# A change to a kernel

A Trainium2 kernel in raw Bass. Each change is traced through the code before it is run; then its result is given, and at the end why.

## The inputs

From the reference program:

~~~python
D_MODEL = 1024
BATCH = 1
SEQ = 1024
DEPTH = 1
MLA_HEADS = 8
QK_NOPE_DIM = 128
QK_ROPE_DIM = 64
V_HEAD_DIM = 128
Q_LORA_RANK = 384
KV_LORA_RANK = 256
MLA_WIDTH = MLA_HEADS * V_HEAD_DIM
QK_HEAD_DIM = QK_NOPE_DIM + QK_ROPE_DIM
ROPE_THETA = 10000.0
ATTN_BLOCK = 128
SSM_HEAD_DIM = 64
SSM_HEADS = 16
SSM_WIDTH = SSM_HEADS * SSM_HEAD_DIM
SSM_GROUPS = 2
SSM_STATE = 128
CONV_WIDTH = 4
CHUNK = 128
CONV_CH = SSM_WIDTH + 2 * SSM_GROUPS * SSM_STATE
MIX_WIDTH = MLA_WIDTH + SSM_WIDTH
IN_SPLITS = (Q_LORA_RANK, KV_LORA_RANK + QK_ROPE_DIM, MLA_WIDTH, CONV_CH, SSM_HEADS, SSM_WIDTH)
IN_WIDTH = sum(IN_SPLITS)
DEEPNORM_ALPHA = (2.0 * DEPTH) ** 0.25
DEEPNORM_BETA = (8.0 * DEPTH) ** -0.25
RMS_EPS = 1e-6
LN_EPS = 1e-5
kernel_name = "hybrid_mla_ssd_parallel_heads_deepnorm_adaln"
_drawn_inputs = setup_inputs
def setup_inputs(seed: int = 0) -> dict:
    key = jax.random.key(seed)
    ks = jax.random.split(key, 20)
    f32 = jnp.float32
    n = lambda k, shape, s: jax.random.normal(k, shape, f32) * s
    L = DEPTH
    dt0 = jnp.exp(jax.random.uniform(ks[12], (L, SSM_HEADS), f32, math.log(1e-3), math.log(1e-1)))
    return {
        "x": jax.random.normal(ks[0], (BATCH, SEQ, D_MODEL), f32),
        "c": jax.random.normal(ks[1], (BATCH, D_MODEL), f32),
        "positions": jnp.broadcast_to(jnp.arange(SEQ, dtype=jnp.int32), (BATCH, SEQ)),
        "w_ada": n(ks[2], (L, D_MODEL, 3 * D_MODEL), 0.5 * D_MODEL ** -0.5),
        "b_ada": n(ks[3], (L, 3 * D_MODEL), 0.02),
        "w_in": n(ks[4], (L, D_MODEL, IN_WIDTH), D_MODEL ** -0.5),
        "q_norm_g": 1.0 + n(ks[5], (L, Q_LORA_RANK), 0.05),
        "w_qb": n(ks[6], (L, Q_LORA_RANK, MLA_HEADS * QK_HEAD_DIM), Q_LORA_RANK ** -0.5),
        "kv_norm_g": 1.0 + n(ks[7], (L, KV_LORA_RANK), 0.05),
        "w_kvb": n(ks[8], (L, KV_LORA_RANK, MLA_HEADS * (QK_NOPE_DIM + V_HEAD_DIM)), KV_LORA_RANK ** -0.5),
        "conv_w": n(ks[9], (L, CONV_WIDTH, CONV_CH), CONV_WIDTH ** -0.5),
        "conv_b": n(ks[10], (L, CONV_CH), 0.02),
        "dt_bias": dt0 + jnp.log(-jnp.expm1(-dt0)),
        "a_log": jnp.log(jax.random.uniform(ks[13], (L, SSM_HEADS), f32, 1.0, 16.0)),
        "d_skip": 1.0 + n(ks[14], (L, SSM_HEADS), 0.1),
        "ssm_norm_g": 1.0 + n(ks[15], (L, SSM_WIDTH), 0.05),
        "w_out": n(ks[16], (L, MIX_WIDTH, D_MODEL), DEEPNORM_BETA * MIX_WIDTH ** -0.5),
        "ln_g": 1.0 + n(ks[17], (L, D_MODEL), 0.05),
        "ln_b": n(ks[18], (L, D_MODEL), 0.02),
    }
def setup_inputs(seed=0):
    import zlib
    import numpy as np
    out = dict(_drawn_inputs(seed))
    spreads = {}
    factors = {'b_ada': 5.685,
     'q_norm_g': 8.0,
     'w_qb': 4.023,
     'kv_norm_g': 8.0,
     'conv_b': 8.0,
     'd_skip': 5.303,
     'ssm_norm_g': 6.446,
     'ln_b': 2.909}
    for name, (base, spread) in spreads.items():
        noise = np.random.default_rng([zlib.crc32(name.encode()), seed]).standard_normal(out[name].shape)
        drawn = base * np.exp(spread * noise) if base else spread * noise
        out[name] = __import__('jax').numpy.asarray(drawn.astype(out[name].dtype))
    for name, factor in factors.items():
        out[name] = (out[name] * factor).astype(out[name].dtype)
    return out
~~~

## The kernel

This version passes the check below. Parts that the changes do not touch are left out, as marked.

~~~python
from contextlib import ExitStack
import numpy as np
import concourse.bass as bass
from concourse import mybir
F32 = mybir.dt.float32
F32R = mybir.dt.float32r
I32 = mybir.dt.int32
ALU = mybir.AluOpType
ACT = mybir.ActivationFunctionType
AX = mybir.AxisListType
P = 128
D = 1024
S = 1024
KT = D // P
HB = 512
NHALF = S // HB
HEADS = 8
ROPE = 64
QW = 192
QLT = 3
KLT = 2
LAT = QLT + KLT
SSM_H = 16
NST = 8
CONVT = 12
TAPS = 4
CHUNKS = S // P
W_KV_ROPE = 640
W_ZATT = 704
W_XBC = 1728
W_DT = 3264
W_ZSSM = 3280
Z_ATT0 = 5
Z_SSM0 = 13
C_CONVW, C_CONVB, C_QG, C_KVG, C_SG, NVEC = 24, 72, 84, 87, 89, 97
ALPHA = 2.0 ** 0.25
RMS_EPS = 1e-6
LN_EPS = 1e-5
SCALE = 192.0 ** -0.5
NEG = -1.0e30
MAGIC = 12582912.0
# ... lines 42 to 44 left out
RT = 4
RING = 4
TURNED = (0, 1, 2, 3, 4, 6, 8, 10)
DT0, AC0 = 64, 96
B0 = 64
R_HI, R_LO, R_SEL, NROPEC = 4, 5, 6, 14
def build_layer(nc, x, c, pos, w_ada, b_ada, w_in, qg, w_qb, kvg, w_kvb, conv_w, conv_b, dt_bias,
                a_log, d_skip, ssmg, w_out, ln_g, ln_b, ropec, out):
    scr = nc.dram_tensor("proj_scratch", [21, P, S], F32).ap()
    scy = nc.dram_tensor("ssm_scratch", [NST, P, S], F32).ap()
    scg = nc.dram_tensor("ssm_gated_scratch", [NST, P, S], F32).ap()
    sco = nc.dram_tensor("attn_scratch", [HEADS, P, S], F32).ap()
    ctx = ExitStack()
    with ctx:
        def at(offset, spec):
            made = []
            for name, shape, dt in spec:
                made.append(nc.alloc_sbuf_tensor_at(name, shape, dt, offset=offset))
                offset += -(-int(np.prod(shape[1:])) * 4 // 32) * 32
            return made, offset
        def sem(name):
            return ctx.enter_context(nc.semaphore(name))
# ... lines 67 to 102 left out
            (f"vl{i}", [P, CHUNKS, P], F32R)])[0] for i in range(2)]
        (rl, pth, ptl, prob, zs, ob), ta_at = at(reg_b + 56 * 1024, [
            ("rl", [P, 2, S], F32), ("pth", [P, CHUNKS, HB], F32R), ("ptl", [P, CHUNKS, HB], F32R),
            ("prob", [P, 2, S], F32), ("zs", [P, S], F32), ("ob", [P, S], F32)])
        (ta, tb, sqa, vt), e = at(ta_at, [("ta", [P, S], F32), ("tb", [P, S], F32), ("sqa", [P, 2, S], F32), ("vt", [P, S], F32)])
        assert e <= top
        MX, OW = HB * 4, D * 4
        slot_at = [reg_a + q * 2 * (MX + OW) for q in range(3)] + [reg_b]
        raw_at = [reg_b + 2 * (MX + OW), reg_b + 3 * (MX + OW), reg_a + 40 * 1024, reg_a + 40 * 1024 + MX + OW]
        mxh, mxl, owh, owl = zip(*[at(o, [(f"mxh{q}", [P, HB], F32R), (f"mxl{q}", [P, HB], F32R), (f"owh{q}", [P, D], F32R),
                                          (f"owl{q}", [P, D], F32R)])[0] for q, o in enumerate(slot_at)])
        mxr, owr = zip(*[at(o, [(f"mxr{q}", [P, HB], F32), (f"owr{q}", [P, D], F32)])[0] for q, o in enumerate(raw_at)])
        (rs,), _ = at(ta_at, [("rs", [P, 2, S], F32)])
        (res, lgb, lbb, yn, bns), e = at(reg_b + 28 * 1024, [
            ("res", [P, CHUNKS, D], F32), ("lgb", [P, D], F32), ("lbb", [P, D], F32), ("yn", [P, RT, D], F32),
            ("bns", [P, CHUNKS, 24], F32)])
        assert e <= ta_at
        bank = [ctx.enter_context(nc.psum_tensor(f"bank{i}", [P, 2, HB], F32)) for i in range(4)]
        def bk(i):
            return bank[i // 2][:, i % 2, :]
        FIRST = (2, 3, 0, 1, 4, 5, 6, 7, 8, 9)
        def unit_at(u, h):
            return FIRST.index(u) if isinstance(h, int) and h == 0 else u
        def unit_bank(u, h):
            if isinstance(h, int) and h == 0:
                return bk(4 + FIRST.index(u) % 4)
            return bk(6) if u in (1, 3) else bk(7)
        HW_PART = (slice(0, 768), slice(768, 1280))
        c_in = sem("c_in")
        vec_in = sem("vec_in")
        small_in = sem("small_in")
        x_in = [sem(f"x_in{k}") for k in range(KT)]
        ada_in = [sem(f"ada_in{q}") for q in range(4)]
        colv_mm = sem("colv_mm")
        colv_ready = sem("colv_ready")
        gate_in = sem("gate_in")
        gate_acc = sem("gate_acc")
        gate_mm = sem("gate_mm")
        gate_ready = sem("gate_ready")
        consts = sem("consts")
        eps_ready = sem("eps_ready")
        ada_acc = sem("ada_acc")
        xt_ready = sem("xt_ready")
        uf_ready = sem("uf_ready")
        u_split = sem("u_split")
        u_split_last = sem("u_split_last")
        mod_mm = sem("mod_mm")
        w_in_sem = [sem("w_raw_in0"), sem("w_raw_in1")]
        w_hi = sem("w_hi")
        w_split = sem("w_split")
        proj_ready = sem("proj_ready")
        proj_evac = sem("proj_evac")
        dt_v = sem("dt_v")
# ... lines 156 to 202 left out
        hp_hi = sem("hp_hi")
        hp_evac = sem("hp_evac")
        qr_swapped = sem("qr_swapped")
        qr_sum = sem("qr_sum")
# ... lines 207 to 215 left out
        pv_ready = sem("pv_ready")
        o_ready = sem("o_ready")
        o_out = sem("o_out")
        z_in = sem("z_in")
# ... lines 220 to 249 left out
            def __init__(self, eng, s):
                self.eng, self.s, self.n, self.base = eng, s, 0, 0
            def link(self, ins):
                ins.then_inc(self.s, 1)
                self.n += 1
                self.eng.wait_ge(self.s, self.base + self.n)
            def loop(self, i, per):
                self.start, self.per = self.n, per
                self.base, self.n = self.start + per * i, 0
            def end(self, count):
                assert self.n == self.per, (self.n, self.per)
                self.base, self.n = 0, self.start + self.per * count
        def shift_right(pool, s):
            pool.wait_ge(gain_ready, s + 1)
            pool.tensor_tensor(yn[:, s % RT, HB:D], yn[:, s % RT, HB:D], lbb[:, HB:D], ALU.add).then_inc(y_final_pool, 1)
        def dt_columns(w):
            return w[:, 0, :, ROPE:P].rearrange("p k (r h) -> p k r h", h=16)
        def u_low(eng, k):
            eng.wait_ge(uf_ready, k + 1)
            return eng.tensor_tensor(ul[:, k, :], uf[:, k % 2, :], uh[:, k, :].bitcast(F32), ALU.subtract)
        def rope_sum(eng, h):
            eng.wait_ge(qr_swapped, 32 * h + 32)
            eng.tensor_tensor(ta[:], ta[:], tb[:], ALU.add).then_inc(qr_sum, 1)
        def rope_low(eng, b, h):
            qr = hd[b][4]
            eng.wait_ge(qr_hi, h + 1)
            eng.tensor_tensor(qr[64:128, :], ta[64:128, :], qr[64:128, :].bitcast(F32),
                              ALU.subtract).then_inc(qr_ready, 1)
        w3 = w_in[0].rearrange("(k p) n -> p k n", p=P)
        @block.sync
        def _(sp):
            sp.dma_start(ccol[:], c[0].rearrange("(p t) -> p t", t=KT)).then_inc(c_in, 16)
            def vectors():
                for dst, src in (
                    (vrow[0:24], b_ada[0].rearrange("(t p) -> t p", p=P)),
                    (vrow[24:72], conv_w[0].rearrange("k (j p) -> (k j) p", p=P)),
                    (vrow[72:84], conv_b[0].rearrange("(t p) -> t p", p=P)),
                    (vrow[84:87], qg[0].rearrange("(t p) -> t p", p=P)),
                    (vrow[87:89], kvg[0].rearrange("(t p) -> t p", p=P)),
                    (vrow[89:97], ssmg[0].rearrange("(t p) -> t p", p=P)),
                ):
                    sp.dma_start(dst, src).then_inc(vec_in, 16)
            def small_inputs():
                for dst, src in (
                    (gate_b[:], b_ada[0, 2 * D:3 * D].partition_broadcast(P)),
                    (dsr[:], d_skip[0].partition_broadcast(P)),
                    (rcst[:], ropec),
                    *[(dst[o:o + 16], src[0].rearrange("(h a) -> h a", a=1))
                      for dst, src in ((dtb, dt_bias), (alg, a_log)) for o in range(DT0, P, 16)],
                ):
                    sp.dma_start(dst, src).then_inc(small_in, 16)
# ... lines 301 to 316 left out
            def address(v):
                return v if isinstance(v, int) else sp.snap(v)
            def load_tile(p, col, wait):
                src = w3[:, :, bass.ds(address(col), P)]
                if wait is not None:
                    sp.wait_ge(w_split, wait)
                sp.dma_start(wraw[:, p], src).then_inc(w_in_sem[p], 16)
            def store_z(tile, p, i):
                dst = scr[bass.ds(address(i), 1)]
                sp.wait_ge(proj_evac, tile)
                sp.dma_start(dst, ost[:, p, :]).then_inc(z_out[p], 16)
            def store_y(i):
                col = address(i * P)
                sp.wait_ge(y_evac, 4 * i + 4)
                sp.dma_start(scy[:, :, bass.ds(col, P)].rearrange("j p l -> p j l"), xd[:]).then_inc(y_out, 16)
# ... lines 332 to 372 left out
            def latent(t):
                sp.wait_ge(w_split, 33 + t if t < 2 else 34)
                if t >= 2:
                    sp.wait_ge(lat_split, t - 1)
                sp.dma_start(wraw[:, t % 2], scr[t].rearrange("p (k n) -> p k n", n=P)).then_inc(lat_in[t % 2], 16)
# ... lines 378 to 393 left out
            def swap_q(h):
                sp.wait_ge(hp_evac, 2 if isinstance(h, int) and h == 0 else 10 * h + 4)
                sp.dma_start(tb[0:64], ta[64:128]).then_inc(qr_swapped, 16)
                sp.dma_start(tb[64:128], ta[0:64]).then_inc(qr_swapped, 16)
            swap_q(0)
            def mixed_and_weights(n):
                q, half, kt = n % RING, n // 16, n % 16
                if n >= RING:
                    sp.wait_ge(e_split, 2 * (n - RING) + 2)
                sp.dma_start(owr[q][:], w_out[0, kt * P:(kt + 1) * P, :]).then_inc(ow_in[q], 16)
                if kt == HEADS - 1:
                    sp.wait_ge(o_out, 16 * HEADS)
                src = sco[kt] if kt < HEADS else scg[kt - HEADS]
                sp.dma_start(mxr[q][:], src[:, half * HB:(half + 1) * HB]).then_inc(mx_in[q], 16)
            def head_io(h, fill):
                if fill and not (isinstance(h, int) and h == HEADS - 2):
                    head_weights(h + 2, h + 2)
                z_att, z_ssm, head = address(h + Z_ATT0), address(h + Z_SSM0), address(h)
                if not isinstance(h, int) or h > 0:
                    sp.wait_ge(o_ready, 2 * h)
                sp.dma_start(zs[:], scr[bass.ds(z_att, 1)]).then_inc(z_in, 16)
                if not fill:
# ... lines 416 to 427 left out
                sp.dma_start(scg[bass.ds(head, 1)], rl[:, 1, :]).then_inc(yg_out, 16)
                sp.wait_ge(o_ready, 2 * h + 2)
                sp.dma_start(sco[bass.ds(head, 1)], ob[:]).then_inc(o_out, 16)
            def store_rows(s):
                sp.wait_ge(y_final, s + 1)
                sp.wait_ge(y_final_pool, s + 1)
                sp.dma_start(out[0, s * P:(s + 1) * P, :], yn[:, s % RT, :]).then_inc(done[s % RT], 16)
# ... lines 435 to 454 left out
        def _(pool):
# ... lines 456 to 466 left out
            def split_tile(p, tile, cols=P):
                pool.wait_ge(w_hi, tile + 1)
                pool.tensor_tensor(wl[:, p, :, 0:cols], wraw[:, p, :, 0:cols], wh[:, p, :, 0:cols].bitcast(F32),
                                   ALU.subtract).then_inc(w_split, 1)
# ... lines 471 to 493 left out
            def weights_low(h, part):
                r = HW_PART[part]
                pool.wait_ge(hw_hi, 2 * h + part + 1)
                pool.tensor_tensor(hwl[:, r], hwr[:, r], hwh[:, r].bitcast(F32), ALU.subtract).then_inc(hw_split, 1)
            for t in range(LAT):
                if t == 2:
                    weights_low(0, 0)
                    weights_low(0, 1)
                hi, lo = (v[:, t, :] if t < QLT else w[:, t - QLT, :] for v, w in ((qlh, ckh), (qll, ckl)))
                pool.wait_ge(lat_hi, t + 1)
                pool.tensor_tensor(lo, wraw[:, t % 2].rearrange("p k n -> p (k n)"), hi.bitcast(F32),
                                   ALU.subtract).then_inc(lat_split, 1)
            def ssm_tile(h, g):
                pool.wait_ge(y_in, 16 * h + 16)
                pool.wait_ge(zy_in, 16 * h + 16)
                pool.tensor_tensor(rl[:, 1, :], rl[:, 1, :], rl[:, 0, :], ALU.mult).then_inc(yg_ready, 1)
                pool.wait_ge(yg_ready, h + 1)
                ch.link(pool.tensor_tensor(rl[:, 0, :], rl[:, 1, :], rl[:, 1, :], ALU.mult))
                pool.tensor_tensor(sqa[:, g, :], sqa[:, g, :], rl[:, 0, :], ALU.add).then_inc(sqa_ready, 1)
            def rope_query(b, h):
                rope_sum(pool, h)
                rope_low(pool, b, h)
                pool.wait_ge(qr_ready, h + 1)
            def fold_gate(n):
                pool.wait_ge(ow_in[n % RING], 16 * (n // RING + 1))
                pool.tensor_tensor(owr[n % RING][:], owr[n % RING][:], gate_b[:], ALU.mult).then_inc(ow_gated, 1)
            def beside_head(h, b):
                weights_low(h + 1, 1)
                ssm_tile(h, 0 if not isinstance(h, int) else h // 4)
                rope_query(1 - b, h + 1)
                if not (isinstance(h, int) and h == HEADS - 2):
                    weights_low(h + 2, 0)
            weights_low(1, 0)
# ... lines 527 to 548 left out
        def _(pe):
            def three(dst, ah, al, bh, bl, start, stop):
                pe.matmul(dst, ah, bh, start=start, stop=False)
                pe.matmul(dst, ah, bl, start=False, stop=False)
                return pe.matmul(dst, al, bh, start=False, stop=stop)
            pe.wait_ge(consts, 4)
            def modulation(k):
                pe.wait_ge(ada_acc, k + 1)
                for part in range(2):
                    mm = pe.matmul(bk(6)[:, 2 * k + part:2 * k + part + 1], acc[:, k % 2, part * P:(part + 1) * P],
                                   ones[:, 0:1], start=True, stop=True)
                mm.then_inc(mod_mm, 1)
            def x_transposes(k):
                pe.wait_ge(x_in[k], 16)
                if k >= 1:
                    pe.wait_ge(uf_ready, k)
                for s in range(CHUNKS):
                    m = pe.transpose(bk(4 + s // 4)[:, (s % 4) * P:(s % 4 + 1) * P],
                                     xin[:, s, k * P:(k + 1) * P], ident[:])
                m.then_inc(xt_ready, 1)
            def proj_mm(p, n, k, start, stop, cols=P):
                r = slice(n * HB, (n + 1) * HB)
                return three(bk(2 * p + n)[0:cols], wh[:, p, k, 0:cols], wl[:, p, k, 0:cols],
                             uh[:, k, r], ul[:, k, r], start, stop)
            x_transposes(0)
# ... lines 574 to 576 left out
            for k in range(KT):
# ... lines 578 to 582 left out
                if k < KT - 2:
                    pe.wait_ge(u_split, k + 1)
                else:
                    pe.wait_ge(u_split_last, k - (KT - 3))
                for p in range(2):
# ... lines 588 to 591 left out
            def proj_tile(p, tile):
                pe.wait_ge(w_split, tile + 1)
                for n in range(NHALF):
                    pe.wait_ge(proj_evac, 2 * tile + n - 3)
                    for k in range(KT):
                        mm = proj_mm(p, n, k, k == 0, k == KT - 1)
                    mm.then_inc(proj_ready, 1)
# ... lines 599 to 617 left out
            def proj_part(p, n, part, tile):
# ... lines 619 to 623 left out
                for k, q in steps:
                    a = wl if q == 2 else wh
                    b = ul if q == 1 else uh
                    mm = pe.matmul(bk(2 * p + n), a[:, p, k, :], b[:, k, n * HB:(n + 1) * HB],
                                   start=(k == 0 and q == 0), stop=(k == KT - 1 and q == 2))
                if part == 2:
                    mm.then_inc(proj_ready, 1)
            def acum_rows(r, c):
                if r == 0:
                    pe.wait_ge(bd_ready, c + 1)
                    pe.wait_ge(xdt_ready, c + 1)
                if r >= 2:
                    pe.wait_ge(arg_ready, 4 * c + r - 1)
                for i in range(2):
                    j = 2 * r + i
                    mm = pe.matmul(bk(4 + r % 2)[:, 2 * i * P:2 * (i + 1) * P], selc[:, j:j + 1].to_broadcast([P, P]),
                                   bd[:].rearrange("p q l -> p (q l)"), start=True, stop=True)
                mm.then_inc(acb_ready, 1)
            def y_round(r, c):
                pe.wait_ge(g_ready, 4 * c + r + 1)
                if r >= 2:
                    pe.wait_ge(y_evac, 4 * c + r - 1)
                for i in range(2):
                    j = 2 * r + i
                    d = bk(6 + r % 2)[:, i * 256:(i + 1) * 256]
                    pe.matmul(d, xdt[:, j * P:(j + 1) * P], dec[:, r % 2, i * 256:(i + 1) * 256], start=True, stop=False)
                    mm = pe.matmul(d, state[:, j * P:(j + 1) * P], cts[:, r % 2, i * 256:(i + 1) * 256],
                                   start=False, stop=True)
                mm.then_inc(y_ready, 1)
            def chunk(c, fills):
                parts = iter([(p, n, part) for p in range(2) for n in range(2) for part in range(3)])
                assert sum(fills) == 12
                def fill(count):
                    for _ in range(count):
                        p, n, part = next(parts)
                        proj_part(p, n, part, 2 * c + 18 + p)
# ... lines 660 to 679 left out
                fill(fills[5])
                y_round(2, c)
                fill(fills[6])
                y_round(3, c)
                fill(fills[7])
                if isinstance(c, int) and c == CHUNKS - 1:
                    return
                pe.wait_ge(xdte_ready, c + 1)
                for g in range(2):
                    mm = pe.matmul(bk(4 + g), bdt[:, B0 + g * P:B0 + (g + 1) * P], xdte[:, g * HB:(g + 1) * HB],
                                   start=True, stop=True)
                mm.then_inc(st_ready, 1)
            chunk(0, (5, 1, 1, 1, 1, 1, 1, 1))
            with pe.Fori(1, CHUNKS - 1) as c:
                chunk(c, (2, 2, 1, 2, 2, 1, 1, 1))
            chunk(CHUNKS - 1, (2, 2, 1, 2, 2, 1, 1, 1))
            pe.wait_ge(lat_split, QLT)
            pe.wait_ge(y_evac, 4 * CHUNKS)
            wq = [t[:, 0:768].rearrange("p (k n) -> p k n", n=256) for t in (hwh, hwl)]
            wk = [t[:, 768:1280].rearrange("p (k n) -> p k n", n=256) for t in (hwh, hwl)]
            def head_proj(u, b, h):
                if isinstance(h, int) and h == 0 and u == 4:
                    pe.wait_ge(lat_split, LAT)
                if unit_at(u, h) in (0, 4):
                    pe.wait_ge(hw_split, 2 * h + u // 4 + 1)
                if not (isinstance(h, int) and h == 0):
                    if u != 1:
                        pe.wait_ge(hp_evac, 10 * h + (0, 0, 1, 2, 3, 5, 6, 7, 8, 9)[u])
                    elif not (isinstance(h, int) and h == 1):
                        pe.wait_ge(o_ready, 2 * h - 2)
                elif u >= 4:
                    pe.wait_ge(hp_evac, max(u - 3, 8 if u >= 8 else 0))
                bk7 = unit_bank(u, h)
                n = u % 2
                r = slice(n * HB, (n + 1) * HB)
                if u < 4:
                    m0 = P * (u // 2)
                    for k in range(QLT):
                        mm = three(bk7, wq[0][:, k, m0:m0 + P], wq[1][:, k, m0:m0 + P], qlh[:, k, r], qll[:, k, r],
                                   k == 0, k == QLT - 1)
                elif u < 8:
                    m0 = P * (u // 2 - 2)
                    for k in range(KLT):
                        mm = three(bk7, wk[0][:, k, m0:m0 + P], wk[1][:, k, m0:m0 + P], ckh[:, k, r], ckl[:, k, r],
                                   k == 0, k == KLT - 1)
                else:
                    for j in range(4):
                        t = 4 * (u - 8) + j
                        mm = pe.transpose(bk7[:, j * P:(j + 1) * P], vt[:, t * P:(t + 1) * P], ident[:])
                mm.then_inc(hp_ready, 1)
            def scores(i, b, h):
                qnh, qnl, knh, knl, qr, _, _ = hd[b]
                if i == 0:
                    pe.wait_ge(qr_ready, h + 1)
                    pe.wait_ge(hp_evac, 10 * h + 8)
                first = isinstance(h, int) and h == 0 and i < 2
                if not first:
                    pe.wait_ge(exp_done, 8 * h + i - 1)
                q = slice(i * P, (i + 1) * P)
                end = (i + 1) * P
                for k0 in range(0, end, HB):
                    n = max(256, min(HB, end - k0))
                    d = bank[i % 2][:, k0 // HB, 0:n]
                    k = slice(k0, k0 + n)
                    pe.matmul(d, qnh[:, q], knh[:, k], start=True, stop=False)
                    pe.matmul(d, qnh[:, q], knl[:, k], start=False, stop=False)
                    pe.matmul(d, qnl[:, q], knh[:, k], start=False, stop=False)
                    pe.matmul(d, qr[:, q], krh[:, k], start=False, stop=False)
                    mm = pe.matmul(d, qr[:, q], krl[:, k], start=False, stop=True)
                mm.then_inc(s_ready, 1)
            def turn_probs(i, h):
                pe.wait_ge(p_ready, 8 * h + i + 1)
                for t0 in range(0, i + 1, 4):
                    n = TURNED[i] + t0 // 4
                    if not (isinstance(h, int) and h == 0 and n < 2):
                        pe.wait_ge(pt_split, 12 * h + n - 1)
                    for t in range(t0, min(i + 1, t0 + 4)):
                        mm = pe.transpose(bk(4 + n % 2)[:, (t - t0) * P:(t - t0 + 1) * P],
                                          prob[:, i % 2, t * P:(t + 1) * P], ident[:])
                    mm.then_inc(pt_ready, 1)
            def values(g, b, h, fill):
                vh, vl = hd[b][5:]
                if g == 0:
                    pe.wait_ge(hp_evac, 10 * h + (14 if fill else 10))
                pe.wait_ge(pt_split, 12 * h + (4, 12)[g])
                if not (isinstance(h, int) and h == 0 and g == 0):
                    pe.wait_ge(o_ready, 2 * h + g)
                last = 4 * g + 3
                for t in range(last + 1):
                    c0 = max(0, t - 4 * g) * P
                    mm = three(bk(6)[:, c0:HB], vh[:, t, :], vl[:, t, :], pth[:, t, c0:HB], ptl[:, t, c0:HB],
                               t == 0, t == last)
                mm.then_inc(pv_ready, 1)
            def gated_sum(u):
                if u == 0:
                    pe.wait_ge(sqa_ready, HEADS)
                    pe.wait_ge(hp_evac, 10 * HEADS)
                else:
                    pe.wait_ge(sr_copied, u)
                pe.matmul(bk(7), ones[:], sqa[:, u // 2, (u % 2) * HB:(u % 2 + 1) * HB], start=True,
                          stop=True).then_inc(sr_mm, 1)
            def out_rows(n, s):
                q, half, kt = n % RING, n // 16, n % 16
                if s == 0:
                    pe.wait_ge(e_split, 2 * n + 2)
                if n == 0:
                    for ready, value in (((exp_done, 63),), ((exp_done, 64),), ((pt_split, 96),),
                                         ((o_ready, 16), (sr_copied, 4)))[s]:
                        pe.wait_ge(ready, value)
                if n == 16:
                    pe.wait_ge(res_ready, s + 1)
                rows = slice(s * P, (s + 1) * P)
                for col in range(2):
                    c = slice(col * HB, (col + 1) * HB)
                    mm = three(bk(2 * s + col), mxh[q][:, rows], mxl[q][:, rows], owh[q][:, c], owl[q][:, c],
                               kt == 0, kt == 15)
                if kt == 15:
                    mm.then_inc(bank_done, 1)
                elif s == RT - 1:
                    mm.then_inc(o_mm, 1)
            def head(h, b, fill):
                for i in range(8):
                    if fill:
                        head_proj(i, 1 - b, h + 1)
                    if i + 2 < 8:
                        scores(i + 2, b, h)
                    if i == 4:
                        values(0, b, h, fill)
                    if not fill and i == 7:
                        for n in range(RING):
                            out_rows(n, 0)
                    turn_probs(i, h)
                if fill:
                    head_proj(8, 1 - b, h + 1)
                    scores(0, 1 - b, h + 1)
                    scores(1, 1 - b, h + 1)
                    head_proj(9, 1 - b, h + 1)
                else:
                    for n in range(RING):
                        out_rows(n, 1)
                values(1, b, h, fill)
            for u in FIRST[:8]:
                head_proj(u, 0, 0)
            pe.wait_ge(proj_evac, 68)
            pe.wait_ge(kr_ready, 1)
            scores(0, 0, 0)
            scores(1, 0, 0)
            for u in FIRST[8:]:
                head_proj(u, 0, 0)
            pe.wait_ge(hp_evac, 10)
            head(0, 0, True)
            with pe.Fori(0, 3) as hp:
                head(2 * hp + 1, 1, True)
                head(2 * hp + 2, 0, True)
            head(7, 1, False)
            for s in (2, 3):
                for n in range(RING):
                    if s == 2:
                        gated_sum(n)
                    out_rows(n, s)
            for n in range(RING, 28):
                for s in range(RT):
                    out_rows(n, s)
# ... lines 843 to 846 left out
        def _(act):
# ... lines 848 to 869 left out
            def high(p, arrived, tile, cols=P):
                act.wait_ge(w_in_sem[p], arrived)
                if not isinstance(tile, int) or tile >= 2:
                    act.wait_ge(proj_ready, 2 * tile - 2)
                act.activation(wh[:, p, :, 0:cols], wraw[:, p, :, 0:cols], ACT.Copy).then_inc(w_hi, 1)
            def evac(tile, p, dst):
                for n in range(NHALF):
                    act.wait_ge(proj_ready, 2 * tile + n + 1)
                    act.activation(dst[:, n * HB:(n + 1) * HB], bk(2 * p + n), ACT.Copy).then_inc(proj_evac, 1)
# ... lines 879 to 892 left out
            for t in range(2, 6):
                evac(t, t % 2, qk[:, t - 1, :])
                high(t % 2, 16 * (t // 2 + 2) + (16 if t % 2 == 0 else 0), t + 2)
                if t == 3:
                    act.wait_ge(csn_arg, 1)
# ... lines 898 to 905 left out
            def conv_tile(j, p, free, before):
                if free:
                    act.wait_ge(conv_done, j - 1)
                evac(j + 6, p, xr[:, p, 3:3 + S])
                high(p, 16 * (j // 2 + 5) + (16 if p == 0 else 0), j + 8)
                if before is not None:
                    act.wait_ge(conv_done, j)
                    act.activation(cx[:, before, :], cx[:, before, :], ACT.Silu).then_inc(silu_done, 1)
# ... lines 914 to 919 left out
            with act.Fori(1, 6) as j2:
                for p in range(2):
                    j = 2 * j2 + p
                    act.wait_ge(conv_done, j - 1)
                    evac(j + 6, p, xr[:, p, 3:3 + S])
                    high(p, 16 * j2 + (96 if p == 0 else 80), j + 8)
                    act.wait_ge(conv_done, j)
                    v = cx[:, bass.ds(j - 1, 1), :]
# ... lines 928 to 930 left out
            def z_half(i, p, n):
                act.wait_ge(proj_ready, 4 * i + 36 + 2 * p + n + 1)
                if n == 0:
                    act.wait_ge(z_out[p], 16 * i + 16)
                act.activation(ost[:, p, n * HB:(n + 1) * HB], bk(2 * p + n), ACT.Silu).then_inc(proj_evac, 1)
            def exp_rows(r, c):
                act.wait_ge(acb_ready, 4 * c + r + 1)
                act.activation(exa[:, r % 2, :], bk(4 + r % 2), ACT.Exp).then_inc(exa_ready, 1)
            def exp_decay(r, c):
                act.wait_ge(arg_ready, 4 * c + r + 1)
                act.activation(dec[:, r % 2, :], dec[:, r % 2, :], ACT.Exp).then_inc(dec_ready, 1)
            def chunk(c, more):
# ... lines 943 to 955 left out
                if more:
                    high(0, 16 * c + 192, 2 * c + 20)
                else:
                    weights_high(0, 0)
                    weights_high(0, 1)
# ... lines 961 to 965 left out
                if more:
                    act.activation(cdv[:, 2, :], cdv[:, 1, :], ACT.Exp).then_inc(dte_ready, 1)
                else:
                    latent_high(3)
                z_half(c, 1, 0)
# ... lines 971 to 975 left out
            def weights_high(h, part):
                r = HW_PART[part]
                if part == 0:
                    act.wait_ge(hw_in, 64 * h + 64)
                if not isinstance(h, int) or h > 0:
                    act.wait_ge(hp_ready, 10 * h - (6, 2)[part])
                act.activation(hwh[:, r], hwr[:, r], ACT.Copy).then_inc(hw_hi, 1)
            def latent_high(t):
                hi = qlh[:, t, :] if t < QLT else ckh[:, t - QLT, :]
                act.wait_ge(lat_in[t % 2], 16 * (t // 2 + 1))
                act.activation(hi, wraw[:, t % 2].rearrange("p k n -> p (k n)"), ACT.Copy).then_inc(lat_hi, 1)
# ... lines 987 to 989 left out
            act.wait_ge(y_evac, 4 * CHUNKS)
            def hi_part(u, b, h):
                qnh, _, knh, _, _, vh, _ = hd[b]
                act.wait_ge(hp_ready, 10 * h + unit_at(u, h) + 1)
                n = u % 2
                r = slice(n * HB, (n + 1) * HB)
                if u < 2:
                    act.activation(qnh[:, r], unit_bank(u, h), ACT.Copy).then_inc(hp_hi, 1)
                elif u in (4, 5):
                    act.activation(knh[:, r], unit_bank(u, h), ACT.Copy).then_inc(hp_hi, 1)
                elif u in (6, 7):
                    if u == 6 and not (isinstance(h, int) and h == 0):
                        act.wait_ge(hp_ready, 10 * h)
                    act.activation(vt[:, r], unit_bank(u, h), ACT.Copy).then_inc(hp_evac, 1)
                elif u >= 8:
                    act.activation(vh[:, 4 * (u - 8):4 * (u - 8) + 4, :], unit_bank(u, h).rearrange("p (t v) -> p t v", v=P),
                                   ACT.Copy).then_inc(hp_hi, 1)
            def qr_high(b, h):
                act.wait_ge(qr_sum, h + 1)
                act.activation(hd[b][4][:], ta[:], ACT.Copy).then_inc(qr_hi, 1)
            def probs(i, b, h):
                act.wait_ge(s_max, 8 * h + i + 1)
                if not (isinstance(h, int) and h == 0 and i < 2):
                    act.wait_ge(pt_ready, 12 * h + (-2, 0, 1, 2, 3, 4, 6, 8)[i])
                n = (i + 1) * P
                act.activation(prob[:, i % 2, 0:n], bank[i % 2][:].rearrange("p a b -> p (a b)")[:, 0:n], ACT.Exp,
                               bias=small[:, 8 + i % 2:9 + i % 2], scale=SCALE,
                               accum_out=small[:, 12 + i % 2:13 + i % 2]).then_inc(exp_done, 1)
            def turned_high(i, h):
                for t0 in range(0, i + 1, 4):
                    n = TURNED[i] + t0 // 4
                    w = min(i + 1, t0 + 4) - t0
                    act.wait_ge(pt_ready, 12 * h + n + 1)
                    if n == 4:
                        act.wait_ge(pv_ready, 2 * h + 1)
                    if n == 0 and not (isinstance(h, int) and h == 0):
                        act.wait_ge(pv_ready, 2 * h)
                    act.activation(pth[:, t0:t0 + w, (i % 4) * P:(i % 4 + 1) * P],
                                   bk(4 + n % 2)[:, 0:w * P].rearrange("p (t q) -> p t q", q=P),
                                   ACT.Copy).then_inc(pt_hi, 1)
            def gated_copy(u):
                act.wait_ge(sr_mm, u + 1)
                act.activation(rs[:, u // 2, (u % 2) * HB:(u % 2 + 1) * HB], bk(7), ACT.Identity, bias=rcst[:, 3:4],
                               scale=1.0 / HB).then_inc(sr_copied, 1)
            def out_high(n):
                q = n % RING
                if n == 0:
                    act.wait_ge(hp_ready, 10 * HEADS)
                if n == 3:
                    act.wait_ge(pv_ready, 2 * HEADS - 2)
                if n >= RING:
                    m = n - RING
                    if m % 16 == 15:
                        act.wait_ge(bank_done, RT)
                    else:
                        act.wait_ge(o_mm, m - m // 16 + 1)
                act.wait_ge(ow_gated, n + 1)
                act.activation(owh[q][:], owr[q][:], ACT.Copy).then_inc(e_hi, 1)
                act.wait_ge(mx_in[q], 16 * (n // RING + 1))
                if n % 16 >= HEADS:
                    act.wait_ge(mx_norm, 8 * (n // 16) + n % 16 - 7)
                act.activation(mxh[q][:], mxr[q][:], ACT.Copy).then_inc(e_hi, 1)
            def head(h, b, fill, more=True):
                for i in range(8):
                    if i + 1 < 8:
                        probs(i + 1, b, h)
                    if fill and i not in (2, 3):
                        if i == 5:
                            qr_high(1 - b, h + 1)
                        hi_part(i, 1 - b, h + 1)
                    turned_high(i, h)
                    if fill and more and i == 6:
                        weights_high(h + 2, 0)
                    if not fill:
                        for n in {4: (0,), 5: (1,), 6: (2, 3)}.get(i, ()):
                            out_high(n)
                if fill:
                    hi_part(8, 1 - b, h + 1)
                    probs(0, 1 - b, h + 1)
                    hi_part(9, 1 - b, h + 1)
                    if more:
                        weights_high(h + 2, 1)
            for u in FIRST:
                if u == 6:
                    qr_high(0, 0)
                if u == 8:
                    weights_high(1, 0)
                    probs(0, 0, 0)
                if u not in (2, 3):
                    hi_part(u, 0, 0)
            weights_high(1, 1)
            head(0, 0, True)
            with act.Fori(0, 2) as hp:
                head(2 * hp + 1, 1, True)
                head(2 * hp + 2, 0, True)
            head(5, 1, True)
            head(6, 0, True, False)
            head(7, 1, False)
            for u in range(4):
                gated_copy(u)
            def gated_root():
                act.wait_ge(sr_inverse, 4)
                act.activation(rs[:].rearrange("p g s -> p (g s)"), rs[:].rearrange("p g s -> p (g s)"), ACT.Sqrt
                               ).then_inc(rs_ready, 1)
            def deviation(s):
                act.wait_ge(stat_ready, s + 1)
                act.activation(bns[:, s, 16:17], bns[:, s, 13:14], ACT.Sqrt, bias=small[:, 20:21]).then_inc(root_ln, 1)
            def centred(s):
                act.wait_ge(var_ready, s + 1)
                if s >= RT:
                    act.wait_ge(done[s % RT], 16)
                act.activation(yn[:, s % RT, :], res[:, s, :], ACT.Identity, bias=bns[:, s, 18:19],
                               scale=bns[:, s, 17:18]).then_inc(norm_ready, 1)
# ... lines 1103 to 1114 left out
        def _(dve):
# ... lines 1116 to 1118 left out
            def scaled_sum(dst, w):
                ch.link(dve.tensor_scalar(dst, w(0), ccol[:, 0:1], None, ALU.mult))
                for t in range(1, KT):
                    ins = dve.scalar_tensor_tensor(dst, w(t), ccol[:, t:t + 1], dst, ALU.mult, ALU.add)
                    if t < KT - 1:
                        ch.link(ins)
                return ins
            for k in range(KT):
                dve.wait_ge(ada_in[k % 4], 32 * (k // 4 + 1))
# ... lines 1128 to 1196 left out
            def conv(j, p, taps, bias, dst):
                dve.wait_ge(proj_evac, 2 * j + 14)
                ch.link(dve.tensor_scalar(dst, xr[:, p, 3:3 + S], taps(3), bias, ALU.mult, ALU.add))
                for k in (2, 1):
                    ch.link(dve.scalar_tensor_tensor(dst, xr[:, p, k:k + S], taps(k), dst, ALU.mult, ALU.add))
                dve.scalar_tensor_tensor(dst, xr[:, p, 0:S], taps(0), dst, ALU.mult, ALU.add).then_inc(conv_done, 1)
# ... lines 1203 to 1208 left out
            for t in range(LAT):
                g = 0 if t < QLT else 1
                dve.scalar_tensor_tensor(qk[:, t, :], qk[:, t, :], colv[:, C_QG + t:C_QG + t + 1], rb[:, g, :],
                                         ALU.mult, ALU.mult).then_inc(lat_ready, 1)
# ... lines 1213 to 1225 left out
            def heads(v, a, b):
                return v.rearrange("p (h l) -> p h l", h=a)
            def ssd_round(r, c):
                g = r // 2
# ... lines 1230 to 1246 left out
            def y_out_round(r, c):
                dve.wait_ge(y_ready, 4 * c + r + 1)
                if r == 0:
                    dve.wait_ge(xd_ready, c + 1)
                v = bk(6 + r % 2).rearrange("p (j l) -> p j l", j=2)
                for q in range(2):
                    rows = slice(64 * q, 64 * q + 64)
                    ins = dve.tensor_tensor(xd[rows, 2 * r:2 * r + 2, :], v[rows, :, q * P:(q + 1) * P],
                                            xd[rows, 2 * r:2 * r + 2, :], ALU.add)
                ins.then_inc(y_evac, 1)
            def chunk(c, more):
# ... lines 1258 to 1278 left out
                if not more:
                    y_out_round(3, c)
                    return
                dve.wait_ge(dte_ready, c + 1)
                dve.wait_ge(xdt_ready, c + 1)
# ... lines 1284 to 1295 left out
            chunk(CHUNKS - 1, False)
            def lo_part(u, b, h):
                qnh, qnl, knh, knl, qr, vh, vl = hd[b]
                n = u % 2
                r = slice(n * HB, (n + 1) * HB)
                order = (0, 1, 4, 5, 8, 9)
                if u in order:
                    dve.wait_ge(hp_hi, 6 * h + order.index(u) + 1)
                if u < 2:
                    dve.tensor_tensor(qnl[:, r], unit_bank(u, h), qnh[:, r].bitcast(F32), ALU.subtract).then_inc(hp_evac, 1)
                elif u < 4:
                    dve.wait_ge(hp_ready, 10 * h + unit_at(u, h) + 1)
                    if u == 2 and not (isinstance(h, int) and h == 0):
                        dve.wait_ge(qr_ready, h)
                    dve.tensor_tensor(ta[:, r], unit_bank(u, h), csn[:, r], ALU.mult).then_inc(hp_evac, 1)
                elif u < 6:
                    dve.tensor_tensor(knl[:, r], unit_bank(u, h), knh[:, r].bitcast(F32), ALU.subtract).then_inc(hp_evac, 1)
                elif u >= 8:
                    t = 4 * (u - 8)
                    dve.tensor_tensor(vl[:, t:t + 4, :], unit_bank(u, h).rearrange("p (t v) -> p t v", v=P),
                                      vh[:, t:t + 4, :].bitcast(F32), ALU.subtract).then_inc(hp_evac, 1)
            def row_max(i, h):
                dve.wait_ge(s_ready, 8 * h + i + 1)
                v = bank[i % 2][:].rearrange("p a b -> p (a b)")
                ch.link(dve.tensor_tensor(v[:, i * P:(i + 1) * P], v[:, i * P:(i + 1) * P], mask_qk[:], ALU.add))
                ch.link(dve.tensor_reduce(small[:, 4 + i % 2:5 + i % 2], v[:, 0:(i + 1) * P], AX.X, ALU.max))
                if not (isinstance(h, int) and h == 0 and i < 2):
                    dve.wait_ge(exp_done, 8 * h + i - 1)
                dve.tensor_scalar(small[:, 8 + i % 2:9 + i % 2], small[:, 4 + i % 2:5 + i % 2], -SCALE, None,
                                  ALU.mult).then_inc(s_max, 1)
            def normalise(i, h):
                dve.wait_ge(exp_done, 8 * h + i + 1)
                ch.link(dve.reciprocal(small[:, 16 + i % 2:17 + i % 2], small[:, 12 + i % 2:13 + i % 2]))
                n = (i + 1) * P
                dve.tensor_scalar(prob[:, i % 2, 0:n], prob[:, i % 2, 0:n], small[:, 16 + i % 2:17 + i % 2], None,
                                  ALU.mult).then_inc(p_ready, 1)
            def turned_low(i, h):
                for t0 in range(0, i + 1, 4):
                    n = TURNED[i] + t0 // 4
                    w = min(i + 1, t0 + 4) - t0
                    dve.wait_ge(pt_hi, 12 * h + n + 1)
                    q = slice((i % 4) * P, (i % 4 + 1) * P)
                    dve.tensor_tensor(ptl[:, t0:t0 + w, q], bk(4 + n % 2)[:, 0:w * P].rearrange("p (t q) -> p t q", q=P),
                                      pth[:, t0:t0 + w, q].bitcast(F32), ALU.subtract).then_inc(pt_split, 1)
            def gate_out(g, h):
                dve.wait_ge(pv_ready, 2 * h + g + 1)
                if g == 0:
                    dve.wait_ge(z_in, 16 * h + 16)
                    if not isinstance(h, int) or h > 0:
                        dve.wait_ge(o_out, 16 * h)
                r = slice(g * HB, (g + 1) * HB)
                dve.tensor_tensor(ob[:, r], bk(6), zs[:, r], ALU.mult).then_inc(o_ready, 1)
            def gated_inverse(u):
                dve.wait_ge(sr_copied, u + 1)
                v = rs[:, u // 2, (u % 2) * HB:(u % 2 + 1) * HB]
                dve.reciprocal(v, v).then_inc(sr_inverse, 1)
            def out_low(n):
                q, half, kt = n % RING, n // 16, n % 16
                if kt >= HEADS:
                    j = kt - HEADS
                    if n == HEADS:
                        dve.wait_ge(rs_ready, 1)
                    dve.wait_ge(mx_in[q], 16 * (n // RING + 1))
                    dve.scalar_tensor_tensor(mxr[q][:], mxr[q][:], colv[:, C_SG + j:C_SG + j + 1],
                                             rs[:, j // 4, half * HB:(half + 1) * HB], ALU.mult,
                                             ALU.mult).then_inc(mx_norm, 1)
                dve.wait_ge(e_hi, 2 * n + 1)
                dve.tensor_tensor(owl[q][:], owr[q][:], owh[q][:].bitcast(F32), ALU.subtract).then_inc(e_split, 1)
                dve.wait_ge(e_hi, 2 * n + 2)
                dve.tensor_tensor(mxl[q][:], mxr[q][:], mxh[q][:].bitcast(F32), ALU.subtract).then_inc(e_split, 1)
            def head(h, b, fill):
                normalise(0, h)
                for i in range(8):
                    if i + 1 < 8:
                        normalise(i + 1, h)
                    if fill:
                        lo_part(i, 1 - b, h + 1)
                    if i + 2 < 8:
                        row_max(i + 2, h)
                    turned_low(i, h)
                    if i == 5:
                        gate_out(0, h)
                    if not fill:
                        for n in {4: (0,), 5: (1,), 6: (2, 3)}.get(i, ()):
                            out_low(n)
                if fill:
                    lo_part(8, 1 - b, h + 1)
                    row_max(0, h + 1)
                    row_max(1, h + 1)
                    lo_part(9, 1 - b, h + 1)
                gate_out(1, h)
            for u in FIRST:
                if u == 4:
                    rope_sum(dve, 0)
                if u == 8:
                    rope_low(dve, 0, 0)
                    row_max(0, 0)
                    row_max(1, 0)
                lo_part(u, 0, 0)
            head(0, 0, True)
            per = 2 * (8 * 2 + 8)
            ch.loop(0, per)
            with dve.Fori(0, 3) as hp:
                ch.base, ch.n = ch.start + per * hp, 0
                head(2 * hp + 1, 1, True)
                head(2 * hp + 2, 0, True)
            ch.end(3)
            head(7, 1, False)
            def residual(s):
                dve.wait_ge(bank_done, s + 1)
                return dve.scalar_tensor_tensor(res[:, s, :], res[:, s, :], ALPHA,
                                                bank[s % RT][:].rearrange("p a b -> p (a b)"), ALU.mult, ALU.add)
            def statistics(s):
                ch.link(dve.bn_stats(bns[:, s, 0:6], res[:, s, 0:HB]))
                ch.link(dve.bn_stats(bns[:, s, 6:12], res[:, s, HB:D]))
                dve.bn_aggr(bns[:, s, 12:14], bns[:, s, 0:12]).then_inc(stat_ready, 1)
            def scales(s):
                dve.wait_ge(root_ln, s + 1)
                ch.link(dve.reciprocal(bns[:, s, 17:18], bns[:, s, 16:17]))
                dve.scalar_tensor_tensor(bns[:, s, 18:19], bns[:, s, 12:13], -1.0, bns[:, s, 17:18], ALU.mult,
                                         ALU.mult).then_inc(var_ready, 1)
            def gain(s):
                dve.wait_ge(norm_ready, s + 1)
                dve.tensor_tensor(yn[:, s % RT, :], yn[:, s % RT, :], lgb[:], ALU.mult).then_inc(gain_ready, 1)
                dve.wait_ge(gain_ready, s + 1)
                dve.tensor_tensor(yn[:, s % RT, 0:HB], yn[:, s % RT, 0:HB], lbb[:, 0:HB], ALU.add).then_inc(y_final, 1)
# ... lines 1422 to 1444 left out
_INS = ["x", "c", "positions", "w_ada", "b_ada", "w_in", "q_norm_g", "w_qb", "kv_norm_g", "w_kvb", "conv_w", "conv_b",
        "dt_bias", "a_log", "d_skip", "ssm_norm_g", "w_out", "ln_g", "ln_b"]
def constants():
    half = ROPE // 2
    inv = (np.float32(1.0) / np.power(np.float32(10000.0), np.arange(half, dtype=np.float32) / np.float32(half))).astype(np.float32)
    phase = np.repeat([np.pi / 2, np.pi / 2, np.pi, 0.0], half)
    t = np.zeros((P, NROPEC), np.float32)
    t[:, 0], t[:, 1], t[:, 2], t[:, 3] = np.tile(inv, 4), phase, phase / (2 * np.pi), RMS_EPS
    t[0:16, R_HI], t[16:32, R_HI], t[16:32, R_LO] = 1.0, -1.0, 1.0
    for j in range(8):
        for block in range(2):
            head = 2 * j + block
            t[[32 * block + head, 32 * block + 16 + head], R_SEL + j] = 1.0
    return t
def kernel(**inputs):
    import concourse.bacc as bacc
# ... lines 1461 to 1463 left out
    for name in _INS:
        a = np.ascontiguousarray(inputs[name])
        arrays[f"in_{name}"] = a
        args.append(nc.dram_tensor(f"in_{name}", a.shape, mybir.dt.from_np(a.dtype), kind="ExternalInput").ap())
    arrays["in_constants"] = constants()
    args.append(nc.dram_tensor("in_constants", [P, NROPEC], F32, kind="ExternalInput").ap())
    args.append(nc.dram_tensor("out_0", [1, S, D], F32, kind="ExternalOutput").ap())
    build_layer(nc, *args)
    r = run_bass_kernel_spmd(nc, [arrays], core_ids=[0])
    return r.results[0]["out_0"]
~~~

## The check

Each version is built for the chip and then run in the instruction-level simulator with its race detector on. The run must end, and the outputs must be finite and agree with the reference within bounds. A version can fail by a data race, a semaphore race, a deadlock, NaN or inf, wrong values, a read of memory that it has not written, or a refusal by the build. The simulator fills memory that was never written with NaN and refuses most reads of bytes that still belong to an earlier tile. The race detector takes semaphore waits and drains, with what follows from them, as order. Queue order serves between TensorE's matmuls and transposes, except in the row-tile case below; on another engine it does not order a compute instruction's write after an earlier compute instruction's read, whatever the distance. It also counts as data races, when nothing orders them, two engines on one PSUM bank and 32-partition quadrant, reads included; two matmuls from different row tiles of one tiling mode into one bank and quadrant; and two Pool instructions in which different Q7 cores both read or both write the same 16 partitions, the cores being counted from each operand's start partition. A wait on an engine's compute instruction covers its earlier compute instructions. Most reads of SBUF or PSUM bytes last written under another tensor's name are refused, padding included.

## Change 1, to the kernel above

~~~diff
--- before.py
+++ after.py
@@ -126,7 +126,7 @@
         def unit_bank(u, h):
             if isinstance(h, int) and h == 0:
                 return bk(4 + FIRST.index(u) % 4)
-            return bk(6) if u in (1, 3) else bk(7)
+            return bk(6) if u in (1, 3, 9) else bk(7)
         HW_PART = (slice(0, 768), slice(768, 1280))
         c_in = sem("c_in")
         vec_in = sem("vec_in")
@@ -703,7 +703,9 @@
                 if unit_at(u, h) in (0, 4):
                     pe.wait_ge(hw_split, 2 * h + u // 4 + 1)
                 if not (isinstance(h, int) and h == 0):
-                    if u != 1:
+                    if u == 9:
+                        pe.wait_ge(o_ready, 2 * h - 1)
+                    elif u != 1:
                         pe.wait_ge(hp_evac, 10 * h + (0, 0, 1, 2, 3, 5, 6, 7, 8, 9)[u])
                     elif not (isinstance(h, int) and h == 1):
                         pe.wait_ge(o_ready, 2 * h - 2)
@@ -764,6 +766,8 @@
                 pe.wait_ge(pt_split, 12 * h + (4, 12)[g])
                 if not (isinstance(h, int) and h == 0 and g == 0):
                     pe.wait_ge(o_ready, 2 * h + g)
+                elif fill:
+                    pe.wait_ge(hp_evac, 10 * h + 20)
                 last = 4 * g + 3
                 for t in range(last + 1):
                     c0 = max(0, t - 4 * g) * P
@@ -811,9 +815,9 @@
                     turn_probs(i, h)
                 if fill:
                     head_proj(8, 1 - b, h + 1)
+                    head_proj(9, 1 - b, h + 1)
                     scores(0, 1 - b, h + 1)
                     scores(1, 1 - b, h + 1)
-                    head_proj(9, 1 - b, h + 1)
                 else:
                     for n in range(RING):
                         out_rows(n, 1)
@@ -1065,8 +1069,8 @@
                             out_high(n)
                 if fill:
                     hi_part(8, 1 - b, h + 1)
+                    hi_part(9, 1 - b, h + 1)
                     probs(0, 1 - b, h + 1)
-                    hi_part(9, 1 - b, h + 1)
                     if more:
                         weights_high(h + 2, 1)
             for u in FIRST:
@@ -1380,9 +1384,9 @@
                             out_low(n)
                 if fill:
                     lo_part(8, 1 - b, h + 1)
+                    lo_part(9, 1 - b, h + 1)
                     row_max(0, h + 1)
                     row_max(1, h + 1)
-                    lo_part(9, 1 - b, h + 1)
                 gate_out(1, h)
             for u in FIRST:
                 if u == 4:
~~~

### Trace

1. The hunks, in order.
 - `unit_bank`: for h other than the integer 0, unit 9 moves from bk(7) to bk(6).
 - `head_proj`: for those heads, u == 9 waits `o_ready >= 2h-1` in place of `hp_evac >= 10h+9`.
 - `values`: for integer h == 0, g == 0, fill, an added wait `hp_evac >= 10h+20`.
 - PE `head`: unit 9 goes before `scores(0)` and `scores(1)` of the next head.
 - ACT `head`: `hi_part(9)` goes before `probs(0)`.
 - DVE `head`: `lo_part(9)` goes before the two `row_max` calls.

2. Is the new `values` wait reachable? In `values`, the first branch is `if not (isinstance(h, int) and h == 0 and g == 0)`, so the `elif fill` runs only in `values(0, 0, 0, True)`, called at i == 4 of `head(0, 0, True)`. There it waits for `hp_evac >= 20`.

3. Counting hp_evac. Each head's units give one increment each: u 0,1 (DVE), 2,3 (DVE), 4,5 (DVE), 6,7 (ACT `vt`), 8,9 (DVE), ten in all. Head 0 gives 10. The value 20 therefore needs all ten units of head 1, units 8 and 9 included. The g == 0 branch just above already has `pe.wait_ge(hp_evac, 10 * h + (14 if fill else 10))`, i.e. 14.

4. What has PE issued by `values(0,0,0,True)`? In `head`, at i = 4: `head_proj(0..4, 1, 1)`, `scores(2..6)`, then `values(0)`. Head 1 units 5 to 9 come later in PE program order: units 5, 6, 7 at i = 5, 6, 7, units 8 and 9 after the loop. Could hp_evac reach 20 without them?

5. `hi_part(5, 1, 1)` waits `hp_ready >= 10+5+1 = 16`; hp_ready is incremented only by `mm.then_inc(hp_ready, 1)` in `head_proj`. By the `values` call PE has posted 10 + 5 = 15. Units 5 to 9 cannot be evacuated: `lo_part(5)` waits `hp_hi`, from `hi_part(5)`; `hi_part(6)` needs 17; `lo_part(8)` needs hp_hi of unit 8. The highest hp_evac is 10 + 5 = 15. PE waits for 20 and its later instructions, the only ones that could raise it, sit behind the wait in the same queue.

6. Could `fill` be falsy there, or h not an integer? `head(0, 0, True)` passes h = 0 and fill True, and `values(0, b, h, fill)` passes both on. The branch is taken. Could the `elif` bind to another `if`? Its indentation matches `if not (...)`, which is False for h = 0, g = 0. It binds there.

7. Does the `values(1, 0, 0)` call matter, where 20 would be reachable? At g = 1 the first branch is taken (`o_ready >= 1`), so the new wait is absent there. The wait applies only at the early call.

8. Does another line raise hp_evac outside these? In the printed lines only `hi_part` (u 6,7) and `lo_part` increment it. Several ranges are left out, but the consumers' own counts (`10 * h + 8`, `10 * HEADS`) agree with ten per head.

9. The remaining places: unit 9 on bk(6). For h = 1, `o_ready >= 1`, raised by `gate_out(0, 0)`, which reads bk(6) after `values(0)`. So unit 9 writes after that read. For later h, `2h-1` is `gate_out(0, h-1)` likewise. The next user of bk(6), `values(1, b, h-1)`, waits `o_ready >= 2(h-1)+1`, which is the same value and does not cover `lo_part(9)`'s read of bk(6).

10. Does something else cover it? Between unit 9 and `values(1)` PE runs `scores(0)` of the next head, with `hp_evac >= 10h+8`, and `scores(1)`, with `exp_done`. Neither reaches the evacuation of unit 9 (the 10th), on the count: `scores(0)` for head 1 needs 18. `hi_part(9)` reads bk(6) on ACT and `lo_part(9)` on DVE; for each h ≥ 1 nothing printed orders `values(1)`'s start=True matmul into bk(6) after `lo_part(9)`'s read. That would be a race, since the Trainium skill says two engines on one PSUM bank and quadrant collide.

11. Which is met first? The wait of step 2 comes in the first head at i = 4, before any unit 9 on bk(6) is issued. It holds on every schedule. PE stops, DVE then waits on `pv_ready >= 1` in `gate_out(0, 0)`, and ACT waits on `hp_ready >= 16`. All engines wait for ever.

12. Forecast: the run stalls at PE's `pe.wait_ge(hp_evac, 10 * h + 20)` in head 0; the possible race of step 10 lies beyond it.

Verdict before the run: it deadlocks (chance of passing: 3 in 100).

### Result

The version deadlocked.

~~~text
DeadlockException: Deadlock detected!
simulate(): machine quiescent with 37 timeline(s) still parked — deadlock:
  core 0 I-2232: parked on SemWait { wait: SyncWait { sync_type: semaphore, id: 186, ant_name: Some("hp_evac"), wait_mode: sem_ge_imm, wait_value: Some(20), wait_reg: None }, receive_overhead_ns: 29 }
  core 0 I-403: parked on SemWait { wait: SyncWait { sync_type: semaphore, id: 199, ant_name: Some("o_ready"), wait_mode: sem_ge_imm, wait_value: Some(2), wait_reg: None }, receive_overhead_ns: 0 }
  core 0 I-4409: parked on SemWait { wait: SyncWait { sync_type: semaphore, id: 195, ant_name: Some("pt_ready"), wait_mode: sem_ge_imm, wait_value: Some(5), wait_reg: None }, receive_overhead_ns: 4 }
  core 0 I-5865: parked on SemWait { wait: SyncWait { sync_type: semaphore, id: 196, ant_name: Some("pt_hi"), wait_mode: sem_ge_imm, wait_value: Some(5), wait_reg: None }, receive_overhead_ns: 7 }
~~~

## Trying a fix

Steps 2 to 5 found it: I-2232 is PE's `hp_evac` wait for 20. I-4409 (`pt_ready` 5) and I-5865 (`pt_hi` 5) are `turned_high(4)` and `turned_low(4)` behind it. The wait belongs at `g == 1` for every filled head, which also closes step 10.

~~~diff
--- before.py
+++ after.py
@@ -767,5 +767,5 @@
                 if not (isinstance(h, int) and h == 0 and g == 0):
                     pe.wait_ge(o_ready, 2 * h + g)
-                elif fill:
+                if g == 1 and fill:
                     pe.wait_ge(hp_evac, 10 * h + 20)
                 last = 4 * g + 3
~~~

At `g == 1` PE has already issued all ten units of head `h + 1`, and DVE runs `lo_part(9)` before `gate_out(1, h)`, so `10 * h + 20` is reachable. That count also covers both engines' reads of bk(6), because `lo_part(9)` waits on `hp_hi`. Unit 9 itself waits for `gate_out(0, h)`, and the later `hp_evac` increments follow PE's wait. The remaining risk is a left-out line that relied on the old order. Chance of passing: 92 in 100.

The patched version passed the check.

The run confirms that `hp_evac` 20 is reachable at `g == 1` and that `values(1, …)` after `lo_part(9, …)` raises no race; nothing was run on a chip. The patch cures the fault and keeps unit 9 on bk(6), ahead of the next head's scores. It gives up only an overlap that the shared bank forbids, the start of `values(1, …)` beside unit 9's evacuation. The printed code shows no other place to mend.

## Why change 1 failed

The deciding rule comes from the code: a wait cannot be met by increments that come from, or depend on, instructions queued behind it on the same engine. Here ACT and DVE raise `hp_evac`, but for units 5 to 9 of head 1 only after PE's later matmuls and transposes. Before the change, `values(0, 0, 0, True)` asked only for `hp_evac` 14, which units 0 to 3 of head 1 supply, and unit 9 used bk(7), apart from `values`. A chip would hang too (not run); the Trainium skill's page on debugging hangs lists unsatisfiable semaphore waits as a cause.

The trace in hindsight. The forecast was right, for the right cause; steps 4 and 5 decided it.

Step 11 is false in two places. "DVE then waits on `pv_ready >= 1`" is wrong: DVE stops earlier, in `turned_low(4, 0)`, before `gate_out(0, 0)` at i == 5. "ACT waits on `hp_ready >= 16`" is wrong: ACT stops earlier, in `turned_high(4, 0)`, since `hi_part(5, 1, 1)` comes only at i == 5.

Step 10's race between `values(1, …)` and `lo_part(9, …)` on bk(6) lies past the hang, so no run showed it. The patched version does not have it: its wait of 10h + 20 covers unit 9. Step 8 leaned on left-out ranges; the unmet wait supports it.

To carry over. When a wait is added to an engine's stream, count the increments that instructions already issued can produce, and check that the rest do not depend on that engine's later instructions; check which loop trip and which branch the wait really sits in.
